# A change to a kernel

A Trainium2 kernel in Tile. Each change is traced through the code before it is run; then its result is given, and at the end why.

## The inputs

From the reference program:

~~~python
D_MODEL = 1024
BATCH = 1
SEQ = 512
DEPTH = 1
CHUNK = 64
D_MIX = D_MODEL
GDN_HEADS = 4
GDN_HEAD_DIM = 128
GDN_WIDTH = GDN_HEADS * GDN_HEAD_DIM
SC_WIDTH = D_MIX - GDN_WIDTH
SC_GROUPS = 8
GDN_CONV = 4
SC_CONV = 3
D_FF = -(-8 * D_MODEL // (3 * 256)) * 256
RMS_EPS = 1e-6
L2_EPS = 1e-6
Q_OFF = 0
K_OFF = GDN_WIDTH
V_OFF = 2 * GDN_WIDTH
Z_OFF = 3 * GDN_WIDTH
A_OFF = 4 * GDN_WIDTH
BETA_OFF = A_OFF + GDN_HEADS
SCB_OFF = BETA_OFF + GDN_HEADS
SCC_OFF = SCB_OFF + SC_WIDTH
SCH_OFF = SCC_OFF + SC_WIDTH
D_IN = SCH_OFF + SC_WIDTH
SSM_D_INNER = D_MODEL
SSM_HEAD_DIM = 64
SSM_HEADS = SSM_D_INNER // SSM_HEAD_DIM
SSM_GROUPS = 4
SSM_STATE = 128
SSM_CONV = 4
SSM_CHUNK = 128
SSM_CONV_DIM = SSM_D_INNER + 2 * SSM_GROUPS * SSM_STATE
ATT_D = D_MODEL
ATT_HEAD_DIM = 64
ATT_HEADS = ATT_D // ATT_HEAD_DIM
ATT_BLOCK = 128
IN_SPLITS = (SSM_D_INNER, SSM_CONV_DIM, SSM_HEADS, ATT_D, ATT_D, ATT_D, ATT_HEADS, ATT_D, D_MODEL, D_MODEL)
_drawn_inputs = setup_inputs
def setup_inputs(seed=0):
    out = dict(first_inputs(seed))
    for name, value in second_inputs(seed + 1).items():
        if name != "x":
            out[name + "_2"] = value
    return out
def setup_inputs(seed=0):
    import zlib
    import numpy as np
    out = dict(_drawn_inputs(seed))
    spreads = {}
    factors = {'norm1_w': 4.298, 'gdn_norm_w': 48.699, 'norm2_w': 35.129, 'conv_b_2': 2.716}
    for name, (base, spread) in spreads.items():
        noise = np.random.default_rng([zlib.crc32(name.encode()), seed]).standard_normal(out[name].shape)
        drawn = base * np.exp(spread * noise) if base else spread * noise
        out[name] = __import__('jax').numpy.asarray(drawn.astype(out[name].dtype))
    for name, factor in factors.items():
        out[name] = (out[name] * factor).astype(out[name].dtype)
    return out
~~~

## The kernel

This version passes the check below. Parts that the changes do not touch are left out, as marked.

~~~python
import collections
import heapq
import concourse.bass as bass
from concourse import mybir
from concourse._compat import with_exitstack
F32 = mybir.dt.float32
F32R = mybir.dt.float32r
AF = mybir.ActivationFunctionType
ALU = mybir.AluOpType
AX = mybir.AxisListType
ADD, SUB, MUL, MAX = ALU.add, ALU.subtract, ALU.mult, ALU.max
P = 128
S = 512
D = 1024
KT = D // P
NT = S // P
EPS = 1e-6
GH = 4
SH = 16
CAPS = {"raw": 2, "hi": 3, "lo": 3, "pg": 69, "x4": 3, "sk": 4, "ps": 8}
TAP = None
class Op:
    __slots__ = ("eng", "fn", "dur", "tail", "prio", "deps", "succ", "nd", "ready", "allocs", "touch", "start", "end",
                 "func", "nbytes", "what", "idx")
class Program:
    LAT = {"PE": 200.0, "DVE": 150.0, "ACT": 160.0, "POOL": 120.0, "SP": 960.0}
    NEAR, FAR = 300, 2500
    WINDOW = ("pg", "ps")
    ANY = ("Copy", "Identity", "Square", "Abs")
    def __init__(self, nc, caps):
        self.nc = nc
        self.caps = caps
        self.ops = []
        self.acc = {}
        self.tiles = {}
        self.ntouch = {}
        self.keep = {}
        self.cls = {}
        self.shift = 0
        self.page_cls = ("m", 0)
    def reg(self, t, tag, cls=None, keep=0):
        if tag == "pg":
            cls, keep = self.page_cls
        self.tiles[t.name] = tag
        self.keep[t.name] = keep
        self.cls[t.name] = (tag, cls)
        return t
    @staticmethod
    def region(ap):
        shp = ap.tensor.shape
        f = 1
        for d in list(shp)[1:]:
            f *= d
        p0, f0 = divmod(ap.offset, f)
        f1 = f0 + 1
        for st, n in list(ap.ap)[1:]:
            f1 += st * (n - 1)
        return p0, p0 + ap.shape[0], f0, f1
    def cost(self, eng, m, args, kw, out, ins):
        n = 1
        for d in list(out.shape)[1:]:
            n *= d
        ptr = sum(93.0 for a in ins[1:] if a.shape[-1] == 1 and len(a.shape) == 2)
        psum = any(bass.MemoryType.PSUM in str(a.space) for a in ins + [out])
        if eng == "PE":
            if m == "transpose":
                return 109.0
            w = 1
            for d in list(ins[0].shape)[1:]:
                w *= d
            if ins[0].dtype == F32R:
                return max(n * 0.4217, w * 0.836, 20.0)
            return 2 * max(n * 0.836, w * 0.836, 25.0)
        if eng == "ACT":
            return n * 0.833 + (51 if psum else 94) + ptr + (93 if kw.get("accum_out") is not None else 0)
        if eng == "DVE":
            if m == "tensor_reduce":
                n = 1
                for d in list(ins[0].shape)[1:]:
                    n *= d
            if m == "reciprocal":
                return n * 6.25 + 68
            half = m in ("tensor_copy", "tensor_scalar", "memset") and not psum
            return n * (0.52 if half else 1.042) + 68 + (61 if ptr and m != "tensor_tensor" else 0)
        if eng == "POOL":
            if kw.get("op") == ALU.pow:
                return 180.0 * n + 60
            if m == "tensor_tensor":
                return 2.25 * n + 73
            return (0.78 if m == "memset" else 1.1) * n + 75
        return 60.0
    def record(self, eng, target, m, args, kw):
        aps, outs, ins = [], [], []
        args = [a[:] if type(a).__name__ == "Tile" else a for a in args]
        kw = {k: (a[:] if type(a).__name__ == "Tile" else a) for k, a in kw.items()}
        first = True
        for k, a in [(None, a) for a in args] + list(kw.items()):
            if type(a).__name__ != "AP":
                continue
            if k in ("out", "accum_out") or (k is None and first and "out" not in kw):
                outs.append(a)
                first = False
            else:
                ins.append(a)
        op = Op()
        i = len(self.ops)
        op.eng, op.func, op.tail, op.nbytes = eng, None, 0.0, 0
        if m == "dma_start":
            op.eng = "SP"
            target = self.nc.sync
            b = 4
            for d in outs[0].shape:
                b *= d
            op.nbytes = b
        op.dur = self.cost(op.eng, m, args, kw, outs[0], ins)
        if op.eng == "ACT":
            f = str(args[2]).split(".")[-1]
            op.func = None if f in self.ANY else f
        op.fn = lambda: getattr(target, m)(*args, **kw)
        op.prio = i + self.shift
        op.what = m + ' ' + outs[0].tensor.name
        op.deps, op.succ, op.allocs, op.touch = {}, [], [], []
        for a, w in [(a, True) for a in outs] + [(a, False) for a in ins]:
            name = a.tensor.name
            if name not in self.tiles:
                continue
            tag = self.tiles[name]
            if name not in self.ntouch:
                assert w, name
                self.ntouch[name] = 0
                if tag in self.caps:
                    op.allocs.append((tag, self.cls[name], self.keep[name]))
            if name not in op.touch:
                op.touch.append(name)
                self.ntouch[name] += 1
            p0, p1, f0, f1 = (0, 1 << 20, 0, 1 << 20) if tag in ("ps", "dram") else self.region(a)
            wr, rd = self.acc.setdefault(name, ([], []))
            for q0, q1, g0, g1, j in wr if not w else wr + rd:
                if q0 < p1 and p0 < q1 and g0 < f1 and f0 < g1 and j != i:
                    op.deps[j] = 1
            if w:
                wr[:] = [r for r in wr if not (p0 <= r[0] and r[1] <= p1 and f0 <= r[2] and r[3] <= f1)]
                rd[:] = [r for r in rd if not (p0 <= r[0] and r[1] <= p1 and f0 <= r[2] and r[3] <= f1)]
                wr.append((p0, p1, f0, f1, i))
            else:
                rd.append((p0, p1, f0, f1, i))
        self.ops.append(op)
    def engine(self, eng, target):
        prog = self
        class Rec:
            def __getattr__(self, m):
                return lambda *args, **kw: prog.record(eng, target, m, args, kw)
        return Rec()
    def order(self):
        ops = self.ops
        for i, op in enumerate(ops):
            op.nd = len(op.deps)
            op.ready = 0.0
            for j in op.deps:
                ops[j].succ.append(i)
        engs = ("PE", "DVE", "ACT", "POOL", "SP")
        free = {e: 0.0 for e in engs}
        fut = {e: [] for e in engs}
        avail = {e: [] for e in engs}
        used = {t: 0 for t in self.caps}
        line = {}
        for i, op in enumerate(ops):
            for t, c, _ in op.allocs:
                line.setdefault(c, collections.deque()).append(i)
        events = {t: [] for t in self.caps}
        blocked = {t: [] for t in self.caps}
        cnt = dict(self.ntouch)
        tend = {}
        ring = bw = 0.0
        low, far, done = 0, [], [False] * len(ops)
        func = None
        out = []
        for i, op in enumerate(ops):
            if op.nd == 0:
                heapq.heappush(fut[op.eng], (0.0, i))
        while len(out) < len(ops):
            best = None
            for e in engs:
                t = free[e]
                while fut[e] and fut[e][0][0] <= t:
                    _, i = heapq.heappop(fut[e])
                    heapq.heappush(avail[e], (ops[i].prio, i))
                if avail[e]:
                    s = t
                elif fut[e]:
                    s = fut[e][0][0]
                else:
                    continue
                if best is None or s < best[0]:
                    best = (s, e)
            if best is None:
                live = {}
                for n, t in self.tiles.items():
                    if t in ("pg", "ps") and 0 < cnt.get(n, 0) < self.ntouch.get(n, 0):
                        k = (t, n.split("_")[0])
                        live[k] = live.get(k, 0) + 1
                print(live)
                for t in blocked:
                    for i in blocked[t][:3]:
                        print(t, i, ops[i].eng, ops[i].what)
                raise RuntimeError("no slots")
            s, e = best
            while fut[e] and fut[e][0][0] <= s:
                _, i = heapq.heappop(fut[e])
                heapq.heappush(avail[e], (ops[i].prio, i))
            _, i = heapq.heappop(avail[e])
            op = ops[i]
            if any(t in self.WINDOW for t, _, _ in op.allocs):
                lim = i - (self.NEAR if e == "SP" else self.FAR)
                if lim > low:
                    heapq.heappush(far, (lim, i))
                    continue
            wait = None
            for t, c, keep in op.allocs:
                while events[t] and events[t][0] <= s:
                    heapq.heappop(events[t])
                    used[t] -= 1
                if line[c][0] != i or used[t] + keep >= self.caps[t]:
                    wait = t, line[c][0] == i
                    break
            if wait is not None:
                t, mine = wait
                if events[t] and mine:
                    heapq.heappush(fut[e], (events[t][0], i))
                else:
                    blocked[t].append(i)
                continue
            for t, c, _ in op.allocs:
                used[t] += 1
                line[c].popleft()
                for j in blocked[t]:
                    heapq.heappush(fut[ops[j].eng], (max(ops[j].ready, s), j))
                blocked[t] = []
            op.start = s
            d = op.dur
            if e == "ACT" and op.func is not None and op.func != func:
                d += 1283.0
                func = op.func
            free[e] = s + d
            end = s + d
            if e == "SP":
                ring = max(ring, s + 60.0) + 475.0
                bw = max(bw, ring + 625.0) + op.nbytes / 360.0
                end = bw
            op.end = end
            out.append(op)
            done[i] = True
            while low < len(ops) and done[low]:
                low += 1
            while far and far[0][0] <= low:
                _, j = heapq.heappop(far)
                heapq.heappush(fut[ops[j].eng], (max(ops[j].ready, s), j))
            for n in op.touch:
                cnt[n] -= 1
                tend[n] = max(tend.get(n, 0.0), end + self.LAT[e])
                if cnt[n] == 0:
                    t = self.tiles[n]
                    if t in events:
                        heapq.heappush(events[t], tend[n])
                        for j in blocked[t]:
                            heapq.heappush(fut[ops[j].eng], (max(ops[j].ready, tend[n]), j))
                        blocked[t] = []
            for j in op.succ:
                o = ops[j]
                lat = 0.0 if o.eng == e and e != "SP" else self.LAT[e] + (60.0 if o.eng == "PE" else 0.0)
                o.ready = max(o.ready, end + lat)
                o.nd -= 1
                if o.nd == 0:
                    heapq.heappush(fut[o.eng], (o.ready, j))
        self.length = max(op.end for op in ops)
        return out
@with_exitstack
def hybrid_kernel(
    ctx, tc,
    x, c, w_ada, b_ada, norm1_w, w_in, conv_qkv_w, A_log, dt_bias, gdn_norm_w, conv_short_w,
    w_out, norm2_w, w_gate, w_up, w_down, norm_f_w, pre_norm_g_2, w_in_2, conv_w_2, conv_b_2,
    dt_bias_2, a_log_2, d_skip_2, ssm_norm_g_2, fgate_b_2, w_branch_ssm_2, w_branch_att_2,
    w_out_2, post_norm_g_2, out,
):
    nc = tc.nc
    caps = dict(CAPS)
    prog = Program(nc, caps)
    V, A, G = prog.engine("DVE", nc.vector), prog.engine("ACT", nc.scalar), prog.engine("POOL", nc.gpsimd)
    T, Q = prog.engine("PE", nc.tensor), prog.engine("SP", nc.sync)
    tt, stt, tsc = V.tensor_tensor, V.scalar_tensor_tensor, V.tensor_scalar
    def pool(name, bufs, **kw):
        return ctx.enter_context(tc.tile_pool(name=name, bufs=bufs, **kw))
    cp = pool("cp", 1)
    sms = pool("sms", 2)
    pools = {t: pool(t, n) for t, n in CAPS.items() if t != "ps"}
    psp = pool("psp", CAPS["ps"], space=bass.MemoryType.PSUM)
    drp = pool("drp", 1, space=bass.MemoryType.DRAM)
    uid = [0]
    def nm(s):
        uid[0] += 1
        return f"{s}_{uid[0]}"
    def tagged(tag, s, shape, dtype=F32):
        return prog.reg(pools[tag].tile(list(shape), dtype, tag=tag, name=nm(s)), tag)
    def pg(s, dtype=F32, shape=(P, S)):
        return tagged("pg", s, shape, dtype)
    def x4(s, shape, dtype=F32):
        return tagged("x4", s, shape, dtype)
    def const(s, shape, dtype=F32):
        return prog.reg(cp.tile(list(shape), dtype, tag=s, name=s), "const")
    def small(s, shape, dtype=F32):
        if s in ("fs", "Pt", "adaacc", "jk1", "jk2"):
            return tagged("sk", s, shape, dtype)
        caps["s_" + s] = 2
        return prog.reg(sms.tile(list(shape), dtype, tag="s_" + s, name=nm(s)), "s_" + s)
    def dram(s, shape):
        return prog.reg(drp.tile(list(shape), F32, tag=s, name=s), "dram")
    def psg(keep=3):
        return prog.reg(psp.tile([P, S], F32, tag="ps", name=nm("ps")), "ps", "g" if keep else "m", keep)
    def psm():
        return psg(0)
    def act(o, i, func, **kw):
        return A.activation(o, i, func, **kw)
    def mm(o, lhsT, rhs, start=True, stop=True):
        T.matmul(o, lhsT, rhs, start=start, stop=stop)
    def tr(o, i):
        n = i.shape[0]
        T.transpose(o, i, ident[:n, :n])
    def tap(name, ap):
        if TAP is not None:
            TAP(Q, nc, name, ap)
    ident = const("ident", [P, P])
    ones = const("ones", [P, P])
# ... lines 333 to 353 left out
    where = {}
    def stage(name, ap, rows, which):
        nonlocal n1, n2
        if which == 1:
            Q.dma_start(st1[n1:n1 + rows, :], ap)
            where[name] = (1, n1, rows)
            n1 += rows
        else:
            Q.dma_start(st2[n2:n2 + rows, :], ap)
            where[name] = (2, n2, rows)
            n2 += rows
    stage("c", c.rearrange("a (k p) -> (a k) p", p=P), 8, 1)
    stage("b_ada", b_ada.rearrange("a (k p) -> (a k) p", p=P), 48, 1)
# ... lines 367 to 377 left out
    colt = [const("col1", [P, P]), const("col2", [P, P])]
    for which, (st, n) in enumerate(((st1, n1), (st2, n2))):
        p_ = psm()
        tr(p_[:, :n], st[:n, :])
        act(colt[which][:, :n], p_[:, :n], AF.Copy)
    for k, (w_, o_, r_) in where.items():
        cols[k] = colt[w_ - 1][:, o_:o_ + r_]
    cact = const("cact", [P, KT])
    act(cact, cols["c"], AF.Silu)
    bsc1 = const("bsc1", [P, 16])
    tsc(bsc1[:, 0:8], cols["b_ada"][:, 8:16], 1.0, None, ADD)
    tsc(bsc1[:, 8:16], cols["b_ada"][:, 32:40], 1.0, None, ADD)
    def bcast_load(name, ap, n):
        t_ = const(name, [P, n])
        Q.dma_start(t_, ap.to_broadcast([P, n]))
        return t_
    dtb_b = bcast_load("dtb_b", dt_bias, GH)
    alog_b = bcast_load("alog_b", A_log, GH)
    dsk_b = bcast_load("dsk_b", d_skip_2, SH)
    def split_into(hi, lo, src32):
        act(hi, src32, AF.Copy)
        tt(lo, src32, hi, op=SUB)
    def wview(w):
        return w[0].rearrange("(k p) n -> p k n", p=P)
    def load_raw(wv, k0, nk, c0):
        raw = tagged("raw", "raw", (P, 8, 256))
        Q.dma_start(raw[:, :nk, :], wv[:, k0:k0 + nk, c0:c0 + 256])
        return raw
    def hilo(shape):
        hi = tagged("hi", "hi", shape, F32R)
        lo = tagged("lo", "lo", shape, F32R)
        return hi, lo
    def load_n(wv, k0, nk, c0):
        raw = load_raw(wv, k0, nk, c0)
        r_ = []
        for j in range(2):
            hi, lo = hilo((P, 8, P))
            split_into(hi[:, :nk], lo[:, :nk], raw[:, :nk, j * P:(j + 1) * P])
            r_.append((hi, lo))
        return r_
    def load_k(wv, c0):
        raw = load_raw(wv, 0, KT, c0)
        r_ = []
        for a in range(2):
            hi, lo = hilo((P, 4, 256))
            split_into(hi, lo, raw[:, 4 * a:4 * a + 4, :])
            r_.append((hi, lo))
        return r_
    def gemm_T(ps, blk, acts, ks, t0=0, tn=S):
        hi, lo = blk
        n = len(ks)
        for i, (wk, ak) in enumerate(ks):
            ah, al = acts[ak]
            mm(ps[:, :tn], hi[:, wk, :], ah[:, t0:t0 + tn], start=(i == 0), stop=False)
            mm(ps[:, :tn], hi[:, wk, :], al[:, t0:t0 + tn], start=False, stop=False)
            mm(ps[:, :tn], lo[:, wk, :], ah[:, t0:t0 + tn], start=False, stop=(i == n - 1))
    def gemm_tok(ps, blk, t, acts, ks):
        for k in ks:
            hi, lo = blk[k // 4]
            ah, al = acts[k]
            ts_ = slice(t * P, (t + 1) * P)
            mm(ps, ah[:, ts_], hi[:, k % 4, :], start=(k == 0), stop=False)
            mm(ps, ah[:, ts_], lo[:, k % 4, :], start=False, stop=False)
            mm(ps, al[:, ts_], hi[:, k % 4, :], start=False, stop=(k == KT - 1))
    K8 = [(k, k) for k in range(KT)]
    def pair(s):
        return pg(s + "h", F32R), pg(s + "l", F32R)
    def rstd_cols(name, ss, n, scale):
        m_ = small(name + "m", [P, n])
        tsc(m_, ss, scale, EPS, MUL, ADD)
        r_ = small(name + "r", [P, n])
        G.tensor_tensor(r_, m_, mhalf[:, :n], op=ALU.pow)
        return r_
    def bcast_cols(ps, col, n, t0=0):
        for t in range(n):
            mm(ps[:, t * P:(t + 1) * P], col[:, t0 + t:t0 + t + 1].to_broadcast([P, P]), ident)
    def softplus(name, o, xin, shape):
        def sm(s):
            return pg(name + s)[:shape[0], :shape[1]] if shape[1] > 64 else small(name + s, shape)
        e = sm("e")
        act(e, xin, AF.Abs)
        act(e, e, AF.Exp, scale=-1.0)
        d_ = sm("d")
        tsc(d_, e, 2.0, None, ADD)
        V.reciprocal(d_, d_)
        tt(e, e, d_, op=MUL)
        s2 = sm("q")
        tt(s2, e, e, op=MUL)
        tsc(d_, s2, 1.0 / 15.0, None, MUL)
        for k in range(6, 0, -1):
            stt(d_, d_, 1.0 / (2 * k + 1), s2, op0=ADD, op1=MUL)
        stt(d_, d_, 1.0, e, op0=ADD, op1=MUL)
        tsc(d_, d_, 2.0, None, MUL)
        stt(o, xin, 0.0, d_, op0=MAX, op1=ADD)
    wav = wview(w_ada)
    def ada_acc(parts):
        raw = tagged("raw", "rawa", (P, 8, 256))
        for i, c0 in enumerate(parts):
            Q.dma_start(raw[:, :, i * P:(i + 1) * P], wav[:, :, c0:c0 + P])
        acc = small("adaacc", [P, 256])
        tsc(acc, raw[:, 0, :], cact[:, 0:1], None, MUL)
        for k in range(1, KT):
            stt(acc, raw[:, k, :], cact[:, k:k + 1], acc, op0=MUL, op1=ADD)
        p_ = psm()
        for i in range(2):
            mm(p_[:, i:i + 1], acc[:, i * P:(i + 1) * P], ones[:, 0:1])
        return p_
    sh = {k: const("sh" + k, [P, KT]) for k in ("1", "2")}
    scl = {k: const("sc" + k, [P, KT]) for k in ("1", "2")}
    gate = {k: const("ga" + k, [P, KT]) for k in ("1", "2")}
    def ada_shift_scale(which, j):
        off = 0 if which == "1" else 3 * D
        bo = 0 if which == "1" else 24
        p_ = ada_acc((off + j * P, off + D + j * P))
        tt(sh[which][:, j:j + 1], p_[:, 0:1], cols["b_ada"][:, bo + j:bo + j + 1], op=ADD)
        o1 = 0 if which == "1" else 8
        stt(scl[which][:, j:j + 1], p_[:, 1:2], bsc1[:, o1 + j:o1 + j + 1],
            cols["norm" + which][:, j:j + 1], op0=ADD, op1=MUL)
    def ada_gate(which, j2):
        off = 2 * D if which == "1" else 5 * D
        bo = 16 if which == "1" else 40
        p_ = ada_acc((off + j2 * 256, off + j2 * 256 + P))
        tt(gate[which][:, 2 * j2:2 * j2 + 2], p_[:, 0:2], cols["b_ada"][:, bo + 2 * j2:bo + 2 * j2 + 2], op=ADD)
    ada_rest = [lambda j=j: ada_gate("1", j) for j in range(4)]
    ada_rest += [lambda j=j: ada_shift_scale("2", j) for j in range(8)]
    ada_rest += [lambda j=j: ada_gate("2", j) for j in range(4)]
    def ada_next(n):
        for _ in range(n):
            if ada_rest:
                ada_rest.pop(0)()
    ssx = small("ssx", [P, 8])
    for t in range(NT):
        for h in range(2):
            jk = pg("jk")
            act(jk, xt[t][h], AF.Square, accum_out=ssx[:, 2 * t + h:2 * t + h + 1])
    ssx4 = small("ssx4", [P, 4])
    sv = ssx[:].rearrange("p (t h) -> p t h", h=2)
    tt(ssx4, sv[:, :, 0], sv[:, :, 1], op=ADD)
    r1 = rstd_cols("r1", ssx4, 4, 1.0 / D)
    Rp = psm()
    bcast_cols(Rp, r1, NT)
    R1 = pg("R1")
    act(R1, Rp, AF.Copy)
    xT = []
    for k in range(KT):
        p_ = psm()
        for t in range(NT):
            tr(p_[:, t * P:(t + 1) * P], xt[t][k // 4][:, (k % 4) * P:(k % 4 + 1) * P])
        o_ = pg("xT")
        act(o_, p_, AF.Copy)
        xT.append(o_)
    xTd = [dram(f"xTd{k}", [P, S]) for k in range(KT)]
    wiv = wview(w_in)
    h1 = []
    NG0 = 6
    g0 = [psg(0) for _ in range(NG0)]
    for k in range(KT):
        ada_shift_scale("1", k)
        tmp = pg("tmp")
        stt(tmp, xT[k], scl["1"][:, k:k + 1], R1, op0=MUL, op1=MUL)
        hh, hl = pair("h1")
        act(hh, tmp, AF.Identity, bias=sh["1"][:, k:k + 1])
        stt(hl, tmp, sh["1"][:, k:k + 1], hh, op0=ADD, op1=SUB)
        h1.append((hh, hl))
        raw = tagged("raw", "raw0", (P, NG0 * P))
        wh, wl = hilo((P, NG0 * P))
        Q.dma_start(raw, wiv[:, k, 0:NG0 * P])
        split_into(wh, wl, raw)
        for j in range(NG0):
            w_ = wh[:, j * P:(j + 1) * P]
            mm(g0[j], w_, hh, start=(k == 0), stop=False)
            mm(g0[j], w_, hl, start=False, stop=False)
            mm(g0[j], wl[:, j * P:(j + 1) * P], hh, start=False, stop=(k == KT - 1))
    def conv4(ps, wcols, bias, func_out):
        acc = pg("cv")
        if bias is None:
            act(acc, ps, AF.Identity, scale=wcols[3])
        else:
            act(acc, ps, AF.Identity, scale=wcols[3], bias=bias)
        for j in range(1, 4):
            stt(acc[:, j:], ps[:, :S - j], wcols[3 - j], acc[:, j:], op0=MUL, op1=ADD)
        act(func_out, acc, AF.Silu)
    def qkvcols(i):
        return [cols["cqkv"][:, j * 12 + i:j * 12 + i + 1] for j in range(4)]
    qT, kT, vT = [], [], []
    def qkv_tile(i, ps):
        o_ = pg("qkv")
        conv4(ps, qkvcols(i), None, o_)
        (qT if i < 4 else kT if i < 8 else vT).append(o_)
    for k in range(KT):
        Q.dma_start(xTd[k], xT[k])
    for j in range(NG0):
        qkv_tile(j, g0[j])
    blk = load_n(wiv, 0, 8, 6 * P)
    for j in range(2):
        p_ = psg()
# ... lines 574 to 582 left out
    for k in range(KT):
        if k:
            mm(pab[:8], wab[:, k, 0:8], h1[k][1], start=False, stop=False)
        mm(pab[:40], wab[:, k, :], h1[k][0], start=(k == 0), stop=(k == KT - 1))
        if k == 0:
            mm(pab[:8], wab[:, k, 0:8], h1[k][1], start=False, stop=False)
    sab = pg("sab")
    act(sab[:40], pab[:40], AF.Copy)
# ... lines 591 to 613 left out
    gg = const("gg", [P, NT, GH])
    stt(gg, spa[:].rearrange("p (t n) -> p t n", n=4), -1.0, eA[:].unsqueeze(1).to_broadcast([P, NT, GH]),
        op0=MUL, op1=MUL)
    bet = small("bet", [P, 16])
    bet3 = bet[:].rearrange("p (t n) -> p t n", n=4)
    act(bet3, ab[:, :, 4:8], AF.Exp, scale=-1.0)
    tsc(bet, bet, 1.0, None, ADD)
    V.reciprocal(bet, bet)
    gg2 = gg[:].rearrange("p t n -> p (t n)")
# ... lines 623 to 628 left out
    def bc(ap, n):
        return ap.unsqueeze(2).to_broadcast([P, ap.shape[1], n])
# ... lines 631 to 634 left out
        p_ = psm()
# ... lines 636 to 643 left out
    for cc in range(NT):
        p_ = psm()
        for h in range(GH):
            tr(p_[:, h * P:(h + 1) * P], kT[h][:, cc * P:(cc + 1) * P])
        for h in range(GH):
            jk = small("jk1", [P, P])
            act(jk, p_[:, h * P:(h + 1) * P], AF.Square, accum_out=ssk[:, cc * 4 + h:cc * 4 + h + 1])
        p3 = p_[:].rearrange("p (h d) -> p h d", d=P)
# ... lines 652 to 657 left out
    ske = small("ske", [P, 16])
    tsc(ske, ssk, EPS, None, ADD)
    isk = small("isk", [P, 16])
    G.tensor_tensor(isk, ske, mhalf, op=ALU.pow)
# ... lines 662 to 669 left out
        p_ = psm()
# ... lines 671 to 681 left out
    qe = small("qe", [P, 16])
    tsc(qe, pq[:, :16], EPS, None, ADD)
    fq = const("fq", [P, 16])
    G.tensor_tensor(fq, qe, mhalf, op=ALU.pow)
    tsc(fq, fq, float(P) ** -0.5, None, MUL)
    fq2 = const("fq2", [P, 16])
    stt(fq2, fq, 1.0 / P, fq, op0=MUL, op1=MUL)
    Nc, AT = [], []
    for cc in range(NT):
# ... lines 691 to 693 left out
        for h2 in range(2):
# ... lines 695 to 700 left out
            for hh in range(2):
                h = 2 * h2 + hh
                stt(n_[:, h, :], p4[:, hh, 0, :], bb[:, cc, h:h + 1], dec[cc][:, h, :], op0=MUL, op1=MUL)
            tt(a_[:, 2 * h2:2 * h2 + 2, :], p4[:, :, 1, :], dec[cc][:, 2 * h2:2 * h2 + 2, :], op=MUL)
        Nc.append(n_)
        AT.append(a_)
    X1 = x4("X1", (P, 32, 32))
    G.memset(X1, 0.0)
    for cc in range(NT):
        for b in range(4):
            q_ = slice(32 * b, 32 * b + 32)
            V.tensor_copy(X1[q_, :, cc * 4:(cc + 1) * 4],
                          Nc[cc][q_, :, q_].rearrange("p h i -> p i h"))
    X2 = x4("X2", (P, 32, 32))
    V.transpose(X2[:].rearrange("p a b -> p (a b)"), X1[:].rearrange("p a b -> p (a b)"))
    X3 = x4("X3", (P, 32, 32))
    X3f = X3[:].rearrange("p a b -> p (a b)")
    G.memset(X3, 0.0)
    G.memset(X3f[:, 0:1024:33], 1.0)
    for s in range(31):
        r_ = 31 - s
        tmp = small("fs", [P, 256])
        t3 = tmp[:, :r_ * (s + 1)].rearrange("p (a b) -> p a b", b=s + 1)
        tt(t3, X2[:, s + 1:, s:s + 1].to_broadcast([P, r_, s + 1]),
           X3[:, s:s + 1, 0:s + 1].to_broadcast([P, r_, s + 1]), op=MUL)
        tt(X3[:, s + 1:, 0:s + 1], X3[:, s + 1:, 0:s + 1], t3, op=SUB)
    X4 = x4("X4", (P, 32, 32))
    V.transpose(X4[:].rearrange("p a b -> p (a b)"), X3f)
    X5 = x4("X5", (P, 32, 32))
    V.transpose(X5[:], X3[:].rearrange("p i j -> p j i"))
    Uc, Tc = [], []
# ... lines 732 to 741 left out
    for cc in range(NT):
        n_, t_, u_ = Nc[cc], Tc[cc], Uc[cc]
        for a0, w in ((0, 32), (64, 32), (0, 64)):
# ... lines 745 to 747 left out
            p3 = p_[:].rearrange("p (h i) -> p h i", h=GH)
            s_ = small("Pt", [P, GH, 64])
            for h in range(GH):
                mm(p3[b_, h, :w], n_[a_, h, b_], t_[a_, h, a_])
# ... lines 752 to 754 left out
            for h in range(GH):
                mm(p3[a_, h, 0:w], s_[b_, h, :w], u_[b_, h, b_])
            tsc(u_[a_, :, b_], p3[a_, :, 0:w], -1.0, None, MUL)
            if w == 32:
                if a0 == 0:
                    V.memset(t_[a_, :, b_], 0.0)
                for h in range(GH):
                    mm(p3[b_, h, 64:64 + w], u_[b_, h, b_], s_[b_, h, :w])
                tsc(t_[b_, :, a_], p3[b_, :, 64:64 + w], -1.0, None, MUL)
    tap("U1", Uc[1][:].rearrange("p a b -> p (a b)"))
    Sst = [None] * GH
# ... lines 766 to 768 left out
    for cc in range(NT):
# ... lines 770 to 778 left out
        for h in range(GH):
            hs = slice(h * P, (h + 1) * P)
            mm(pv[:, hs], Uc[cc][:, h, :], vs[cc][:, h, :], start=True, stop=(cc == 0))
            if cc > 0:
                mm(pv[:, hs], wT[:, h, :], Sst[h], start=False, stop=True)
        vn = pg("vn", shape=(P, GH, P))
        tt(vn, pv[:].rearrange("p (h d) -> p h d", d=P), bc(bb[:, cc, :], P), op=MUL)
# ... lines 786 to 797 left out
        if 0 < cc < NT - 1:
            for h in range(GH):
                stt(Sst[h], Sst[h], eG[:, 2, cc, h:h + 1], pS[:, h * P:(h + 1) * P], op0=MUL, op1=ADD)
        pA = psm()
        for h in range(GH):
            mm(pA[:, h * P:(h + 1) * P], AT[cc][:, h, :], vn[:, h, :])
        o_ = pg("o", shape=(P, GH, P))
        of = o_[:].rearrange("p a b -> p (a b)")
# ... lines 806 to 810 left out
        for h in range(GH):
            jk = small("jk1", [P, P])
            act(jk, o_[:, h, :], AF.Square, accum_out=sso[:, cc * 4 + h:cc * 4 + h + 1])
        c4 = slice(cc * 4, cc * 4 + 4)
        m_ = small("om", [P, 4])
        tt(m_, sso[:, c4], fq2[:, c4], op=MUL)
        tsc(m_, m_, EPS, None, ADD)
        r_ = small("orr", [P, 4])
        G.tensor_tensor(r_, m_, mhalf[:, :4], op=ALU.pow)
# ... lines 820 to 822 left out
    tap("osc3", osc[3][:].rearrange("p a b -> p (a b)"))
    prog.page_cls = ("f", 8)
    zs = []
    for b_ in range(2):
# ... lines 827 to 835 left out
    for h in range(GH):
        p_ = psm()
        for cc in range(NT):
            tr(p_[:, cc * P:(cc + 1) * P], osc[cc][:, h, :])
        y32 = pg("y32")
        stt(y32, p_, cols["gdnw"][:, 0:1], zs[h], op0=MUL, op1=MUL)
        yh, yl = pair("y")
        split_into(yh, yl, y32)
        y1[h] = (yh, yl)
    SB, SC_, SHH = 2056, 2056 + 512, 2056 + 1024
    for b_ in range(2):
# ... lines 847 to 857 left out
        for j in range(2):
# ... lines 859 to 863 left out
            tt(t_, p_, scc[j], op=MUL)
            acc = pg("sca")
            tsc(acc, t_, wc[2], None, MUL)
            for jj in (1, 2):
                stt(acc[:, jj:], t_[:, :S - jj], wc[2 - jj], acc[:, jj:], op0=MUL, op1=ADD)
            scc[j] = acc
        blk = load_n(wiv, 0, 8, SB + b_ * 256)
        ada_next(1)
        for j in range(2):
# ... lines 873 to 878 left out
            y1[4 + 2 * b_ + j] = (yh, yl)
    prog.page_cls = ("m", 0)
    wov = wview(w_out)
    KY = [(k, k) for k in (4, 5, 6, 7, 0, 1, 2, 3)]
    x1 = [None] * KT
    HB = S // 2
    def x1_part(j, ps, t0, tn, accs):
        x_ = x1[j][:, t0:t0 + tn]
        stt(x_, ps[:, :tn], gate["1"][:, j:j + 1], x_, op0=MUL, op1=ADD)
        for t_ in range(t0, t0 + tn, HB):
            hv = t_ // HB
            if accs[hv] is None:
                accs[hv] = pg("nacc")
                act(accs[hv][:, :HB], x1[j][:, t_:t_ + HB], AF.Square)
            else:
                sq = pg("nsq")
                act(sq[:, :HB], x1[j][:, t_:t_ + HB], AF.Square)
                tt(accs[hv][:, :HB], accs[hv][:, :HB], sq[:, :HB], op=ADD)
# ... lines 897 to 909 left out
    for hv in range(2):
# ... lines 911 to 915 left out
        p_ = psm()
# ... lines 917 to 923 left out
        for k in range(KT):
            tmp = pg("tmp")
            stt(tmp[:, :HB], x1[k][:, t0:t0 + HB], scl["2"][:, k:k + 1], R2[:, :HB], op0=MUL, op1=MUL)
            act(h2[k][0][:, t0:t0 + HB], tmp[:, :HB], AF.Identity, bias=sh["2"][:, k:k + 1])
            stt(h2[k][1][:, t0:t0 + HB], tmp[:, :HB], sh["2"][:, k:k + 1], h2[k][0][:, t0:t0 + HB],
                op0=ADD, op1=SUB)
    tap("x1_0", x1[0])
# ... lines 931 to 936 left out
    x2w = []
    for part, (b0, b1) in enumerate(((0, 4), (4, 8), (8, 11))):
        ff = []
        for b_ in range(b0, b1):
            bg = load_n(wgv, 0, 8, b_ * 256)
            if part == 0 and b_ >= 1:
                ada_next(1)
            bu = load_n(wuv, 0, 8, b_ * 256)
            pgt = [psg() for _ in range(2)]
            pup = [psg() for _ in range(2)]
            if b_ == 0:
                for t0 in (0, HB):
                    for j in range(2):
                        gemm_T(pgt[j][:, t0:t0 + HB], bg[j], h2, K8, t0=t0, tn=HB)
            else:
                for j in range(2):
                    gemm_T(pgt[j], bg[j], h2, K8)
# ... lines 954 to 964 left out
        for b_ in range(4):
            blk = load_n(wdv, 2 * b0, nk, b_ * 256)
            for j in range(2):
                n = 2 * b_ + j
                p_ = psg()
                gemm_T(p_, blk[j], ff, [(i, i) for i in range(nk)])
                stt(x1[n], p_, gate["2"][:, n:n + 1], x1[n], op0=MUL, op1=ADD)
                if part == 2:
                    x2[n] = x1[n]
# ... lines 974 to 976 left out
                    u32 = pg("u32")
                    tsc(u32, w_, cols["pren"][:, n:n + 1], None, MUL)
                    split_into(uh, ul, u32)
                    u2[n] = (uh, ul)
# ... lines 981 to 984 left out
                    if n == 0:
                        s1a, s2a = q1, q2
                    else:
                        G.tensor_tensor(s1a, s1a, q1, op=ADD)
                        G.tensor_tensor(s2a, s2a, q2, op=ADD)
    tap("x2w_0", x2w[0])
    p_ = psm()
# ... lines 992 to 1010 left out
    OZ, OX, ODT, OQ, OK_, OV, OF, OZA, OGS, OGA = 0, 1024, 3072, 3088, 4112, 5136, 6160, 6176, 7200, 8224
    ztok = [[pg("z") for _ in range(2)] for _ in range(NT)]
    for nb in range(4):
        blk = load_k(w2v, OZ + nb * 256)
        ps4 = [psg()[:, :256] for _ in range(NT)]
        if nb == 0:
            for k in range(KT):
                for t in range(NT):
                    gemm_tok(ps4[t], blk, t, u2, [k])
        else:
            for t in range(NT):
                gemm_tok(ps4[t], blk, t, u2, range(KT))
# ... lines 1023 to 1097 left out
    p_ = psm()
# ... lines 1099 to 1107 left out
    def cw2cols(i):
        return [cols["cw2"][:, j * 16 + i:j * 16 + i + 1] for j in range(4)]
    BT, CT = [], []
    Btok = []
    def xbc_block(i0):
        blk = load_n(w2v, 0, 8, OX + i0 * P)
        r_ = []
        for j in range(2):
            p_ = psg()
            gemm_T(p_, blk[j], h3, K8)
            o_ = pg("xbc")
            conv4(p_, cw2cols(i0 + j), cols["cb2"][:, i0 + j:i0 + j + 1], o_)
            r_.append(o_)
        return r_
    BT += xbc_block(8) + xbc_block(10)
    for cc in range(NT):
        p_ = psm()
# ... lines 1125 to 1198 left out
        p_ = psm()
# ... lines 1200 to 1203 left out
        act(yh, p_, AF.Copy, scale=gcol)
        stt(yl, p_, gcol, yh, op0=MUL, op1=SUB)
        ys.append((yh, yl))
    prog.page_cls = ("f", 12)
    ya2 = []
    mg = [None] * KT
    wsv, wbv = wview(w_branch_ssm_2), wview(w_branch_att_2)
    def sig_block(off):
        blk = load_n(w2v, 0, 8, off)
        r_ = []
        for j in range(2):
            p_ = psg()
            gemm_T(p_, blk[j], h3, K8)
            o_ = pg("sig")
            act(o_, p_, AF.Sigmoid)
            r_.append(o_)
        return r_
    def attention(q):
        bq = load_n(w2v, 0, 8, OQ + q * 256)
        QS, KS = [], []
# ... lines 1224 to 1260 left out
        prog.page_cls = ("m", 0)
        for j in range(2):
            oT = pg("oT")
            for e in range(2):
# ... lines 1265 to 1288 left out
                PT = []
# ... lines 1290 to 1322 left out
        prog.page_cls = ("f", 12)
# ... lines 1324 to 1381 left out
_INS = ['x', 'c', 'w_ada', 'b_ada', 'norm1_w', 'w_in', 'conv_qkv_w', 'A_log', 'dt_bias', 'gdn_norm_w',
# ... lines 1383 to 1385 left out
_OUTS = [((1, 512, 1024), 'float32')]
def kernel(**inputs):
# ... lines 1388 to 1394 left out
    for name in _INS:
        a = _np.ascontiguousarray(inputs[name])
        arrays[f"in_{name}_dram"] = a
        args.append(nc.dram_tensor(f"in_{name}_dram", a.shape, _mybir.dt.from_np(a.dtype), kind="ExternalInput").ap())
    for i, (shape, dtype) in enumerate(_OUTS):
        dt = _mybir.dt.from_np(_np.dtype(dtype))
        args.append(nc.dram_tensor(f"out_{i}_dram", shape, dt, kind="ExternalOutput").ap())
# ... lines 1402 to 1407 left out
~~~

## The check

Each version is built for the chip and then run in the instruction-level simulator with its race detector on. The run must end, and the outputs must be finite and agree with the reference within bounds. A version can fail by a data race, a semaphore race, a deadlock, NaN or inf, wrong values, a read of memory that it has not written, or a refusal by the build. The simulator fills memory that was never written with NaN and refuses most reads of bytes that still belong to an earlier tile. Tile gives a tile its slot at its first write; tiles of one tag take their slots in the order in which the code first writes them, while other ready work may be reordered; a deadlock over slots is found when the kernel is built.

## Change 1, to the kernel above

~~~diff
--- before.py
+++ after.py
@@ -17,13 +17,15 @@
 EPS = 1e-6
 GH = 4
 SH = 16
-CAPS = {"raw": 2, "hi": 3, "lo": 3, "pg": 69, "x4": 3, "sk": 4, "ps": 8}
+CAPS = {"raw": 2, "hi": 3, "lo": 3, "pg": 68, "x4": 3, "sk": 4, "ac": 2, "ps": 8}
 TAP = None
 class Op:
     __slots__ = ("eng", "fn", "dur", "tail", "prio", "deps", "succ", "nd", "ready", "allocs", "touch", "start", "end",
                  "func", "nbytes", "what", "idx")
 class Program:
     LAT = {"PE": 200.0, "DVE": 150.0, "ACT": 160.0, "POOL": 120.0, "SP": 960.0}
+    SAME = {"PE": 0.0, "DVE": 127.0, "ACT": 120.0, "POOL": 110.0}
+    TICK, COLUMNS = 10240 / 3, 3060
     NEAR, FAR = 300, 2500
     WINDOW = ("pg", "ps")
     ANY = ("Copy", "Identity", "Square", "Abs")
@@ -35,6 +37,7 @@
         self.tiles = {}
         self.ntouch = {}
         self.keep = {}
+        self.first = {}
         self.cls = {}
         self.shift = 0
         self.page_cls = ("m", 0)
@@ -116,6 +119,12 @@
         if op.eng == "ACT":
             f = str(args[2]).split(".")[-1]
             op.func = None if f in self.ANY else f
+        if op.eng == "PE":
+            rows = ins[0].shape[0]
+            n = 1
+            for d in list(outs[0].shape)[1:]:
+                n *= d
+            op.nbytes = n * rows / 128 * (1 if m == "transpose" or ins[0].dtype == F32R else 4)
         op.fn = lambda: getattr(target, m)(*args, **kw)
         op.prio = i + self.shift
         op.what = m + ' ' + outs[0].tensor.name
@@ -128,8 +137,11 @@
             if name not in self.ntouch:
                 assert w, name
                 self.ntouch[name] = 0
+                self.first[name] = i
                 if tag in self.caps:
                     op.allocs.append((tag, self.cls[name], self.keep[name]))
+            if self.first[name] != i:
+                op.deps.setdefault(self.first[name], 0)
             if name not in op.touch:
                 op.touch.append(name)
                 self.ntouch[name] += 1
@@ -156,8 +168,8 @@
         for i, op in enumerate(ops):
             op.nd = len(op.deps)
             op.ready = 0.0
-            for j in op.deps:
-                ops[j].succ.append(i)
+            for j, full in op.deps.items():
+                ops[j].succ.append((i, full))
         engs = ("PE", "DVE", "ACT", "POOL", "SP")
         free = {e: 0.0 for e in engs}
         fut = {e: [] for e in engs}
@@ -174,6 +186,7 @@
         ring = bw = 0.0
         low, far, done = 0, [], [False] * len(ops)
         func = None
+        columns = {}
         out = []
         for i, op in enumerate(ops):
             if op.nd == 0:
@@ -205,6 +218,7 @@
                         print(t, i, ops[i].eng, ops[i].what)
                 raise RuntimeError("no slots")
             s, e = best
+            free[e] = s
             while fut[e] and fut[e][0][0] <= s:
                 _, i = heapq.heappop(fut[e])
                 heapq.heappush(avail[e], (ops[i].prio, i))
@@ -241,6 +255,12 @@
             if e == "ACT" and op.func is not None and op.func != func:
                 d += 1283.0
                 func = op.func
+            if e == "PE":
+                k = int(s / self.TICK)
+                if columns.get(k - 1, 0) < self.COLUMNS:
+                    d *= 2
+                k = int((s + d) / self.TICK)
+                columns[k] = columns.get(k, 0) + op.nbytes
             free[e] = s + d
             end = s + d
             if e == "SP":
@@ -265,9 +285,14 @@
                         for j in blocked[t]:
                             heapq.heappush(fut[ops[j].eng], (max(ops[j].ready, tend[n]), j))
                         blocked[t] = []
-            for j in op.succ:
+            for j, full in op.succ:
                 o = ops[j]
-                lat = 0.0 if o.eng == e and e != "SP" else self.LAT[e] + (60.0 if o.eng == "PE" else 0.0)
+                if not full:
+                    lat = s - end
+                elif o.eng == e and e != "SP":
+                    lat = self.SAME[e]
+                else:
+                    lat = self.LAT[e] + (60.0 if o.eng == "PE" else 0.0)
                 o.ready = max(o.ready, end + lat)
                 o.nd -= 1
                 if o.nd == 0:
@@ -308,7 +333,7 @@
     def const(s, shape, dtype=F32):
         return prog.reg(cp.tile(list(shape), dtype, tag=s, name=s), "const")
     def small(s, shape, dtype=F32):
-        if s in ("fs", "Pt", "adaacc", "jk1", "jk2"):
+        if s in ("fs", "Pt", "jk1", "jk2"):
             return tagged("sk", s, shape, dtype)
         caps["s_" + s] = 2
         return prog.reg(sms.tile(list(shape), dtype, tag="s_" + s, name=nm(s)), "s_" + s)
@@ -470,14 +495,27 @@
         tsc(d_, d_, 2.0, None, MUL)
         stt(o, xin, 0.0, d_, op0=MAX, op1=ADD)
     wav = wview(w_ada)
-    def ada_acc(parts):
-        raw = tagged("raw", "rawa", (P, 8, 256))
-        for i, c0 in enumerate(parts):
-            Q.dma_start(raw[:, :, i * P:(i + 1) * P], wav[:, :, c0:c0 + P])
-        acc = small("adaacc", [P, 256])
-        tsc(acc, raw[:, 0, :], cact[:, 0:1], None, MUL)
-        for k in range(1, KT):
-            stt(acc, raw[:, k, :], cact[:, k:k + 1], acc, op0=MUL, op1=ADD)
+    def ada_acc(c0, step, early=False):
+        acc = tagged("ac", "acc", (P, 256))
+        a3 = acc[:].rearrange("p (s n) -> p s n", s=2)
+        for k0 in range(0, KT, KT if early else 2):
+            kn = KT if early else 2
+            keep, prog.page_cls = prog.page_cls, ("a", 10)
+            raw = tagged("raw" if early else "pg", "rawa", (P, 2, kn, P))
+            prog.page_cls = keep
+            if step == P:
+                Q.dma_start(raw[:].rearrange("p s k n -> p (s k n)").rearrange("p (k n) -> p k n", k=kn),
+                            wav[:, k0:k0 + kn, c0:c0 + 256])
+                rv = raw[:].rearrange("p s k n -> p (s k n)").rearrange("p (k s n) -> p s k n", k=kn, s=2)
+            else:
+                for i in range(2):
+                    Q.dma_start(raw[:, i], wav[:, k0:k0 + kn, c0 + i * step:c0 + i * step + P])
+                rv = raw
+            for i in range(kn):
+                if k0 + i == 0:
+                    tsc(a3, rv[:, :, i], cact[:, 0:1], None, MUL)
+                else:
+                    stt(a3, rv[:, :, i], cact[:, k0 + i:k0 + i + 1], a3, op0=MUL, op1=ADD)
         p_ = psm()
         for i in range(2):
             mm(p_[:, i:i + 1], acc[:, i * P:(i + 1) * P], ones[:, 0:1])
@@ -485,10 +523,10 @@
     sh = {k: const("sh" + k, [P, KT]) for k in ("1", "2")}
     scl = {k: const("sc" + k, [P, KT]) for k in ("1", "2")}
     gate = {k: const("ga" + k, [P, KT]) for k in ("1", "2")}
-    def ada_shift_scale(which, j):
+    def ada_shift_scale(which, j, early=False):
         off = 0 if which == "1" else 3 * D
         bo = 0 if which == "1" else 24
-        p_ = ada_acc((off + j * P, off + D + j * P))
+        p_ = ada_acc(off + j * P, D, early)
         tt(sh[which][:, j:j + 1], p_[:, 0:1], cols["b_ada"][:, bo + j:bo + j + 1], op=ADD)
         o1 = 0 if which == "1" else 8
         stt(scl[which][:, j:j + 1], p_[:, 1:2], bsc1[:, o1 + j:o1 + j + 1],
@@ -496,7 +534,7 @@
     def ada_gate(which, j2):
         off = 2 * D if which == "1" else 5 * D
         bo = 16 if which == "1" else 40
-        p_ = ada_acc((off + j2 * 256, off + j2 * 256 + P))
+        p_ = ada_acc(off + j2 * 256, P)
         tt(gate[which][:, 2 * j2:2 * j2 + 2], p_[:, 0:2], cols["b_ada"][:, bo + 2 * j2:bo + 2 * j2 + 2], op=ADD)
     ada_rest = [lambda j=j: ada_gate("1", j) for j in range(4)]
     ada_rest += [lambda j=j: ada_shift_scale("2", j) for j in range(8)]
@@ -532,14 +570,14 @@
     NG0 = 6
     g0 = [psg(0) for _ in range(NG0)]
     for k in range(KT):
-        ada_shift_scale("1", k)
+        ada_shift_scale("1", k, early=True)
         tmp = pg("tmp")
         stt(tmp, xT[k], scl["1"][:, k:k + 1], R1, op0=MUL, op1=MUL)
         hh, hl = pair("h1")
         act(hh, tmp, AF.Identity, bias=sh["1"][:, k:k + 1])
         stt(hl, tmp, sh["1"][:, k:k + 1], hh, op0=ADD, op1=SUB)
         h1.append((hh, hl))
-        raw = tagged("raw", "raw0", (P, NG0 * P))
+        raw = x4("raw0", (P, NG0 * P))
         wh, wl = hilo((P, NG0 * P))
         Q.dma_start(raw, wiv[:, k, 0:NG0 * P])
         split_into(wh, wl, raw)
~~~

### Trace

1. Hunks in order.
- `CAPS`: `"pg"` 69 to 68, new tag `"ac"` with 2 slots.
- `SAME`, `TICK`, `COLUMNS`: new timing constants. `self.first`: the index of each tile's first writer.
- `record`: PE ops get `op.nbytes`; ops touching a tile get a weak edge, value 0, to its first writer.
- `order`: `succ` holds `(i, full)`; `columns` model; `free[e] = s`; same-engine latency; weak edges.
- `small`: `"adaacc"` leaves tag `sk`.
- `ada_acc(c0, step, early)`: accumulator in `ac`; raw weights in `raw` (early) or `pg` (late, class `("a", 10)`), in chunks of 8 or 2 k-tiles.
- `ada_shift_scale`, `ada_gate`: new call forms. `raw0` moves from `raw` to `x4`.

2. Space. A `pg` tile is [128, 512] fp32, 2048 B, so one slot fewer frees 2048 B. `acc` is (P, 256) fp32, 1024 B, times 2 slots, adding 2048 B. Net change is 0. The early `rawa` is (P,2,8,P), 2048 floats or 8192 B, the same as `(P, 8, 256)`. The late one is (P,2,2,P), 512 floats or 2048 B, exactly a page. `raw0` is 768 floats, 3072 B, under the 4096 B of `X1`. `sk` still holds `fs` and `Pt` of 1024 B, so its size does not move. No tag grows.

3. Does `"ac"` exist everywhere it is looked up? `pools = {t: pool(t, n) for t, n in CAPS.items() if t != "ps"}` creates its pool, and `caps = dict(CAPS)` gives `used`, `events` and `blocked` their keys. It is not in `WINDOW`, so it has no look-ahead limit. Closed.

4. Early data path, k = 0: `ada_acc(off + j * P, D, early)` with step 1024, so the else branch runs. `kn` is 8 and the k0 loop has one trip. `raw[:, 0]` is [128, 8, 128] from columns 0:128, and `raw[:, 1]` comes from 1024:1152, as the two old parts did. `rv[:, :, i]` is [128, 2, 128] with step 1024 over s; `a3` is [128, 2, 128], so `acc[:, 0:128]` is shift and `acc[:, 128:256]` scale. For k = 7 the columns are 896:1024 and 1920:2048. Values are accumulated in the same k order, `tsc` only at `k0 + i == 0`. SBUF operands on VectorE with a [P,1] pointer scalar are legal, and every tensor starts at partition 0.

5. Late gate path: step P. The DMA view is `p (k n) -> p k n` with k = 2, n = 256, so address = k*256 + column. The read view `p (k s n) -> p s k n` gives k*256 + s*128 + n. Hence `rv[:, :, 1]` covers floats 256:512 as s = 0 then s = 1: columns c0..c0+127 and c0+128..c0+255 of row tile k0+1. That matches the old `(off + j2 * 256, off + j2 * 256 + P)`. Trips k0 = 0, 2, 4, 6 use scalars `cact` 0..7 once each. The last, k0 = 6, i = 1, uses `cact[:, 7:8]`.

6. Late scale path (`"2"`): the two DMAs fill floats 0:256 and 256:512. The read for i = 0 spans 0 to 384, and for i = 1 spans 128 to 512. Could `region` miss one DMA? Both spans overlap both writes, so two full edges are recorded. In the early form, i = 0 spans 0:1152 and i = 7 spans 896:2048, again meeting both halves. Nothing reads an unwritten byte.

7. Weak edges. Could `setdefault(..., 0)` demote a real edge? The overlap loop later does `op.deps[j] = 1`, which overwrites 0; when an edge is already 1, `setdefault` leaves it. The case `self.first[name] != i` excludes self edges. All edges point to lower indices, so no cycle arises. In `order`, `nd` counts keys and each is decremented once through `succ`, full or not. For a weak edge `lat = s - end` makes `ready` at least `s`, and the successor enters `fut` only after the first writer is in `out`. The emitted list therefore has the slot-taking write ahead of every other touch of the tile, which is stricter than before.

8. `free[e] = s`: may it lose an op or loop for ever? `s` is either `free[e]` or a later `fut` time, so time only advances. A slot wait pushes `events[t][0]`, which exceeds `s` because all events at or below `s` were popped first. Progress is kept.
`SAME[e]` is read only when `e != "SP"`, and its four keys cover the rest. `op.nbytes` of PE feeds only `columns`; `bw` reads it under `e == "SP"`. `int(s / self.TICK)` less 1 gives the key looked up, `int((s + d) / self.TICK)` the key written. These lines alter estimated times and emission order, not semaphores: Tile still derives synchronization from the emitted order.

9. Slots in the emitted order. An allocation passes only with `used[t] + keep < caps[t]`, and `used` falls only after a tile's `cnt` reached 0, that is, after all its touches are in `out`. So a Tile slot wait always points to earlier instructions, and reuse cannot form a cycle if `order` finishes.

10. Can `order` end in "no slots"? Class `("pg", "a")` needs fewer than 58 pages in use; class `m` may take up to 68. The risk is 58 or more pages held by tiles whose last readers need an adaLN result. For the second gate, printed holders in the FFN are `h2` 16, `x1` 8 and part 0 `ff` about 16: 40, plus temporaries that drain without it. For the first gate, `y1` takes 16, `x1` 8, and `h1` 16 whose readers do not need the gate. Also, class `f` already ran with keep 8 and 12, so 10 lies among tested margins, though that is not proof. Each `a` page is freed after its two k reads, which need only `cact` and `acc`. With `ac` at 2 slots, `acc` frees after two matmuls into an `m` PSUM bank. No closed cycle shows; several `ada_next` sites and page users are left out, so this part is partly unseen.

11. PSUM at the start: six `g0` banks plus one adaLN bank at a time out of 8, as the first-write order is unaltered. `raw0` in `x4` cycles 3 slots over 8 trips and is freed by `split_into`; the `X1` to `X5` tiles come later in that same line. Early `rawa` alone alternates the 2 `raw` slots. Each reader needs only earlier data.

12. `page_cls` is saved in `keep` and restored straight after `tagged`, so later pages retain class `m` or `f`. The raw early tile ignores it, since `reg` tests `tag == "pg"`.

13. Weighing: space is neutral, views match element for element, and edges only get stronger. The riskiest new access is the late weight page in `pg`, read through `rv[:, :, i]`; its overlap with both DMA writes under `region` closes it. What remains is slot starvation in the build through keep 10 with 68 pages, possible but not shown by any line. The forecast is a pass, with deadlock at build as the main alternative.

Verdict before the run: it passes the check (chance of passing: 88 in 100).

### Result

The version passed the check.

## Why change 1 passed

A near version deadlocked:

~~~text
DeadlockException: Deadlock detected!
Tile rawa_517_637 (needed by I-2406, InstDMACopy from kernel.py::119) is waiting for a slot of tag 'pg' of pool 'pg' (bufs=68); all of that tag's slots are held by rawa_100_213, rawa_101_214, rawa_110_223, rawa_111_224, rawa_112_225, rawa_113_226, rawa_122_235, rawa_123_236, rawa_124_237, rawa_125_238, rawa_134_247, rawa_135_248, rawa_136_249, rawa_137_250, rawa_421_541, rawa_422_542, rawa_423_543, rawa_424_544, rawa_427_547, rawa_428_548, rawa_429_549, rawa_430_550, rawa_442_562, rawa_443_563, rawa_444_564, rawa_445_565, rawa_448_568, rawa_449_569, rawa_450_570, rawa_451_571, rawa_479_599, ra [cut]
[cut]
~~~

From that version to this one (the hunks that bear on the fault; 8 others are left out):

~~~diff
--- before.py
+++ after.py
@@ -36,4 +38,5 @@
         self.ntouch = {}
         self.keep = {}
+        self.first = {}
         self.cls = {}
         self.shift = 0
@@ -129,6 +138,9 @@
                 assert w, name
                 self.ntouch[name] = 0
+                self.first[name] = i
                 if tag in self.caps:
                     op.allocs.append((tag, self.cls[name], self.keep[name]))
+            if self.first[name] != i:
+                op.deps.setdefault(self.first[name], 0)
             if name not in op.touch:
                 op.touch.append(name)
@@ -157,6 +169,6 @@
             op.nd = len(op.deps)
             op.ready = 0.0
-            for j in op.deps:
-                ops[j].succ.append(i)
+            for j, full in op.deps.items():
+                ops[j].succ.append((i, full))
         engs = ("PE", "DVE", "ACT", "POOL", "SP")
         free = {e: 0.0 for e in engs}
@@ -275,7 +286,12 @@
                             heapq.heappush(fut[ops[j].eng], (max(ops[j].ready, tend[n]), j))
                         blocked[t] = []
-            for j in op.succ:
+            for j, full in op.succ:
                 o = ops[j]
-                lat = 0.0 if o.eng == e and e != "SP" else self.LAT[e] + (60.0 if o.eng == "PE" else 0.0)
+                if not full:
+                    lat = s - end
+                elif o.eng == e and e != "SP":
+                    lat = self.SAME[e]
+                else:
+                    lat = self.LAT[e] + (60.0 if o.eng == "PE" else 0.0)
                 o.ready = max(o.ready, end + lat)
                 o.nd -= 1
@@ -480,20 +496,25 @@
         stt(o, xin, 0.0, d_, op0=MAX, op1=ADD)
     wav = wview(w_ada)
-    wavs = w_ada[0].rearrange("(k p) (s n) -> p k s n", p=P, n=D)
-    def ada_acc(c0, step):
+    def ada_acc(c0, step, early=False):
         acc = tagged("ac", "acc", (P, 256))
         a3 = acc[:].rearrange("p (s n) -> p s n", s=2)
-        for k2 in range(0, KT, 2):
-            raw = pg("rawa", shape=(P, 2, 2, P))
-            for i in range(2):
-                if step == P:
-                    Q.dma_start(raw[:, i], wav[:, k2 + i, c0:c0 + 256].rearrange("p (s n) -> p s n", s=2))
+        for k0 in range(0, KT, KT if early else 2):
+            kn = KT if early else 2
+            keep, prog.page_cls = prog.page_cls, ("a", 10)
+            raw = tagged("raw" if early else "pg", "rawa", (P, 2, kn, P))
+            prog.page_cls = keep
+            if step == P:
+                Q.dma_start(raw[:].rearrange("p s k n -> p (s k n)").rearrange("p (k n) -> p k n", k=kn),
+                            wav[:, k0:k0 + kn, c0:c0 + 256])
+                rv = raw[:].rearrange("p s k n -> p (s k n)").rearrange("p (k s n) -> p s k n", k=kn, s=2)
+            else:
+                for i in range(2):
+                    Q.dma_start(raw[:, i], wav[:, k0:k0 + kn, c0 + i * step:c0 + i * step + P])
+                rv = raw
+            for i in range(kn):
+                if k0 + i == 0:
+                    tsc(a3, rv[:, :, i], cact[:, 0:1], None, MUL)
                 else:
-                    Q.dma_start(raw[:, i], wavs[:, k2 + i, c0 // D:c0 // D + 2, c0 % D:c0 % D + P])
-            for i in range(2):
-                if k2 + i == 0:
-                    tsc(a3, raw[:, i], cact[:, 0:1], None, MUL)
-                else:
-                    stt(a3, raw[:, i], cact[:, k2 + i:k2 + i + 1], a3, op0=MUL, op1=ADD)
+                    stt(a3, rv[:, :, i], cact[:, k0 + i:k0 + i + 1], a3, op0=MUL, op1=ADD)
         p_ = psm()
         for i in range(2):
~~~

The weak point is a page filled by two DMAs. A late `rawa` with step `D` is written by `raw[:, 0]` and `raw[:, 1]`, floats 0:256 and 256:512. `region` finds no overlap, so the overlap loop draws no edge between them. Only the first recorded DMA carries `op.allocs`; the window or a full class can hold it back, while the second has no dependency and no slot check.

`op.deps.setdefault(self.first[name], 0)` closes this: the second DMA waits until the slot-taking one is in `out`. With step `P` a single DMA fills the page.

The near version split every `rawa` page into the same disjoint halves, without `self.first`. Second halves could be emitted early; Tile gives a slot at the first emitted write, so `used` no longer matched. The message fits: a `rawa` DMA waits for `pg`, and the printed holders are other `rawa` pages, likely half-filled ones whose other DMA comes later. The message does not name that DMA.

The kernel before change 1 also used two DMAs, but on `raw[:, :, i * P:(i + 1) * P]` of (P, 8, 256): spans 0:1920 and 128:2048 overlap in `region`, so the second followed the first.

The deciding rule, a slot at the first write, is the stated Tile rule; the missing edge comes from the code.

On a chip. No chip run of this version is shown, and a pass in the simulator leaves that open.

The trace in hindsight. The forecast was right. Step 7 decided it: the weak edge puts "the slot-taking write ahead of every other touch of the tile", and step 9's slot count rests on that. Neither step saw why it is needed: the new halves are disjoint, where the old spans 0:1920 and 128:2048 overlapped. Step 6 tested reads against writes, not write against write, and step 13 ranked a different line as the riskiest. Step 13 is also false in "edges only get stronger": the full edge between the two DMAs of the old page becomes a weak one for the disjoint halves.

Step 11 is false in "one adaLN bank at a time": 8 banks less six `g0` leave two, and no printed line limits adaLN to one.

Step 10 rested on left-out page users and an approximate `ff` count; the pass settles that `order` finishes and Tile finds no slot cycle with `keep` 10 and 68 pages.

To carry over. When a tile's fill is split into several DMAs under a scheduler that counts the slot only at the first recorded write, check that every other write is ordered after that one, even where the written ranges are disjoint.
